# Split-fp32r chunk-state matmuls in the SSD scan: new operand tiles, shared scratch slots and a retimed PE weave

A Trainium2 kernel in Tile, reviewed for correctness before it was run.

## The reference

~~~python
import math
import jax
import jax.numpy as jnp
from jax import lax
import numpy as np
D_MODEL = 1024
BATCH = 1
SEQ = 512
DEPTH = 2
N_A_LAYERS = DEPTH // 2
N_B_LAYERS = DEPTH - N_A_LAYERS
SSM_EXPAND = 2
D_INNER = SSM_EXPAND * D_MODEL
SSM_HEAD_DIM = 64
SSM_HEADS = D_INNER // SSM_HEAD_DIM
SSM_GROUPS = 4
SSM_HEADS_PER_GROUP = SSM_HEADS // SSM_GROUPS
SSM_STATE = 128
SSM_CONV = 4
SSM_CHUNK = 128
SSM_CONV_DIM = D_INNER + 2 * SSM_GROUPS * SSM_STATE
SSM_IN_DIM = D_INNER + SSM_CONV_DIM + SSM_HEADS
ATT_HEAD_DIM = 64
ATT_HEADS = D_MODEL // (2 * ATT_HEAD_DIM)
ATT_V_DIM = 2 * ATT_HEAD_DIM
ATT_BLOCK = 128
K_DIM = ATT_HEADS * 2 * ATT_HEAD_DIM
V_TOTAL = ATT_HEADS * ATT_V_DIM
NUM_BUCKETS = 32
MAX_DISTANCE = 128
FFN_DIM = 256 * ((8 * D_MODEL // 3 + 255) // 256)
FFN_CONV = 3
EPS = 1e-6
kernel_name = 'yoco_mamba2_diffattn_convffn'
def rms_norm(x, g):
    xf = x.astype(jnp.float32)
    y = xf * lax.rsqrt(jnp.mean(xf * xf, axis=-1, keepdims=True) + EPS)
    return y.astype(x.dtype) * g
def causal_dwconv(u, w, b):
    k_w = w.shape[0]
    s = u.shape[1]
    up = jnp.pad(u, ((0, 0), (k_w - 1, 0), (0, 0)))
    y = up[:, 0:s] * w[0]
    for k in range(1, k_w):
        y = y + up[:, k:k + s] * w[k]
    return y + b
def segsum(a):
    t = a.shape[-1]
    cs = jnp.cumsum(a, axis=-1)
    d = cs[..., :, None] - cs[..., None, :]
    mask = jnp.tril(jnp.ones((t, t), dtype=bool))
    return jnp.where(mask, d, -jnp.inf)
def ssd_chunked(xdt, a, bm, cm):
    b, s, h, p = xdt.shape
    g, r, l = SSM_GROUPS, SSM_HEADS_PER_GROUP, SSM_CHUNK
    c = s // l
    xc = xdt.reshape(b, c, l, g, r, p)
    ac = a.reshape(b, c, l, g, r).transpose(0, 3, 4, 1, 2)
    bc = bm.reshape(b, c, l, g, SSM_STATE)
    cc = cm.reshape(b, c, l, g, SSM_STATE)
    a_cs = jnp.cumsum(ac, axis=-1)
    decay_in = jnp.exp(segsum(ac))
    cb = jnp.einsum('bclgn,bcsgn->bcgls', cc, bc)
    y_diag = jnp.einsum('bcgls,bgrcls,bcsgrp->bclgrp', cb, decay_in, xc)
    decay_states = jnp.exp(a_cs[..., -1:] - a_cs)
    states = jnp.einsum('bclgn,bgrcl,bclgrp->bcgrpn', bc, decay_states, xc)
    states0 = jnp.concatenate([jnp.zeros_like(states[:, :1]), states], axis=1)
    chunk_tot = jnp.pad(a_cs[..., -1], ((0, 0), (0, 0), (0, 0), (1, 0)))
    decay_chunk = jnp.exp(segsum(chunk_tot))
    new_states = jnp.einsum('bgrzc,bcgrpn->bzgrpn', decay_chunk, states0)
    states_in = new_states[:, :-1]
    y_off = jnp.einsum('bclgn,bcgrpn,bgrcl->bclgrp', cc, states_in, jnp.exp(a_cs))
    return (y_diag + y_off).reshape(b, s, h, p)
def mamba2_mixer(x, ln_g, in_w, conv_w, conv_b, dt_bias, a_log, d_skip, norm_g, out_w):
    b, s, _ = x.shape
    zxbcdt = rms_norm(x, ln_g) @ in_w
    z = zxbcdt[..., :D_INNER]
    xbc = zxbcdt[..., D_INNER:D_INNER + SSM_CONV_DIM]
    dt = zxbcdt[..., D_INNER + SSM_CONV_DIM:]
    xbc = jax.nn.silu(causal_dwconv(xbc, conv_w, conv_b))
    gn = SSM_GROUPS * SSM_STATE
    xs = xbc[..., :D_INNER].reshape(b, s, SSM_HEADS, SSM_HEAD_DIM)
    bm = xbc[..., D_INNER:D_INNER + gn].reshape(b, s, SSM_GROUPS, SSM_STATE)
    cm = xbc[..., D_INNER + gn:].reshape(b, s, SSM_GROUPS, SSM_STATE)
    dt = jax.nn.softplus(dt.astype(jnp.float32) + dt_bias.astype(jnp.float32))
    a = dt * (-jnp.exp(a_log.astype(jnp.float32)))
    xs32 = xs.astype(jnp.float32)
    y = ssd_chunked(xs32 * dt[..., None], a, bm.astype(jnp.float32), cm.astype(jnp.float32))
    y = y + xs32 * d_skip.astype(jnp.float32)[:, None]
    y = y.reshape(b, s, D_INNER) * jax.nn.silu(z.astype(jnp.float32))
    y = rms_norm(y.reshape(b, s, SSM_GROUPS, D_INNER // SSM_GROUPS),
                 norm_g.reshape(SSM_GROUPS, D_INNER // SSM_GROUPS)).reshape(b, s, D_INNER)
    return y @ out_w
def conv_ffn(x, ln_g, up_w, conv_w, conv_b, down_w):
    u = causal_dwconv(rms_norm(x, ln_g) @ up_w, conv_w, conv_b)
    gate, up = u[..., :FFN_DIM], u[..., FFN_DIM:]
    return (jax.nn.silu(gate) * up) @ down_w
def shared_kv(x, kv_ln_g, kv_w, k_norm_g):
    b, s, _ = x.shape
    kv = rms_norm(x, kv_ln_g) @ kv_w
    k = kv[..., :K_DIM].reshape(b, s, ATT_HEADS, 2, ATT_HEAD_DIM)
    v = kv[..., K_DIM:].reshape(b, s, ATT_HEADS, ATT_V_DIM)
    return rms_norm(k, k_norm_g), v
def t5_bucket(dist):
    n = jnp.maximum(dist, 0)
    max_exact = NUM_BUCKETS // 2
    nf = jnp.maximum(n, 1).astype(jnp.float32)
    large = max_exact + (jnp.log(nf / max_exact) / math.log(MAX_DISTANCE / max_exact)
                         * (NUM_BUCKETS - max_exact)).astype(jnp.int32)
    large = jnp.minimum(large, NUM_BUCKETS - 1)
    return jnp.where(n < max_exact, n, large)
def diff_attention(x, k, v, rel_bias, ln_g, q_w, q_norm_g, lam_vecs, subln_g, out_w, lam_init):
    b, s, _ = x.shape
    q = (rms_norm(x, ln_g) @ q_w).reshape(b, s, ATT_HEADS, 2, ATT_HEAD_DIM)
    q = rms_norm(q, q_norm_g)
    lv = lam_vecs.astype(jnp.float32)
    lam = jnp.exp(jnp.sum(lv[0] * lv[1])) - jnp.exp(jnp.sum(lv[2] * lv[3])) + lam_init
    scale = ATT_HEAD_DIM ** -0.5
    nb = s // ATT_BLOCK
    qb = q.reshape(b, nb, ATT_BLOCK, ATT_HEADS, 2, ATT_HEAD_DIM).transpose(1, 0, 2, 3, 4, 5)
    kpos = jnp.arange(s)
    def block(args):
        qblk, i = args
        qpos = i * ATT_BLOCK + jnp.arange(ATT_BLOCK)
        dist = qpos[:, None] - kpos[None, :]
        bias = rel_bias[t5_bucket(dist)].astype(jnp.float32).transpose(2, 0, 1)
        logits = jnp.einsum('bqhcd,bkhcd->bhcqk', qblk, k).astype(jnp.float32) * scale
        logits = logits + bias[None, :, None]
        logits = jnp.where(dist >= 0, logits, -jnp.inf)
        p = jax.nn.softmax(logits, axis=-1)
        attn = p[:, :, 0] - lam * p[:, :, 1]
        return jnp.einsum('bhqk,bkhd->bqhd', attn.astype(v.dtype), v)
    o = lax.map(block, (qb, jnp.arange(nb)))
    o = o.transpose(1, 0, 2, 3, 4).reshape(b, s, ATT_HEADS, ATT_V_DIM)
    o = rms_norm(o, subln_g) * (1.0 - lam_init)
    return o.reshape(b, s, V_TOTAL) @ out_w
def setup_inputs(seed: int = 0) -> dict:
    key = jax.random.key(seed)
    ks = jax.random.split(key, 32)
    f32 = jnp.float32
    def nrm(k, shape, scale):
        return jax.random.normal(k, shape, f32) * scale
    def gain(k, shape):
        return 1.0 + 0.02 * jax.random.normal(k, shape, f32)
    na, nb = N_A_LAYERS, N_B_LAYERS
    dt = jnp.exp(jax.random.uniform(ks[6], (na, SSM_HEADS), f32)
                 * (math.log(0.1) - math.log(0.001)) + math.log(0.001))
    return {
        'x': nrm(ks[0], (BATCH, SEQ, D_MODEL), 1.0),
        'ssm_ln_g': gain(ks[1], (na, D_MODEL)),
        'ssm_in_w': nrm(ks[2], (na, D_MODEL, SSM_IN_DIM), D_MODEL ** -0.5),
        'ssm_conv_w': nrm(ks[3], (na, SSM_CONV, SSM_CONV_DIM), SSM_CONV ** -0.5),
        'ssm_conv_b': nrm(ks[4], (na, SSM_CONV_DIM), 0.02),
        'ssm_dt_bias': dt + jnp.log(-jnp.expm1(-dt)),
        'ssm_a_log': jnp.log(jax.random.uniform(ks[7], (na, SSM_HEADS), f32, 1.0, 16.0)),
        'ssm_d': gain(ks[8], (na, SSM_HEADS)),
        'ssm_norm_g': gain(ks[9], (na, D_INNER)),
        'ssm_out_w': nrm(ks[10], (na, D_INNER, D_MODEL), D_INNER ** -0.5),
        'kv_ln_g': gain(ks[11], (D_MODEL,)),
        'kv_w': nrm(ks[12], (D_MODEL, K_DIM + V_TOTAL), D_MODEL ** -0.5),
        'k_norm_g': gain(ks[13], (ATT_HEAD_DIM,)),
        'rel_bias': nrm(ks[14], (NUM_BUCKETS, ATT_HEADS), 0.5),
        'attn_ln_g': gain(ks[15], (nb, D_MODEL)),
        'q_w': nrm(ks[16], (nb, D_MODEL, K_DIM), D_MODEL ** -0.5),
        'q_norm_g': gain(ks[17], (nb, ATT_HEAD_DIM)),
        'lam_vecs': nrm(ks[18], (nb, 4, ATT_HEAD_DIM), 0.1),
        'subln_g': gain(ks[19], (nb, ATT_V_DIM)),
        'attn_out_w': nrm(ks[20], (nb, V_TOTAL, D_MODEL), V_TOTAL ** -0.5),
        'ffn_ln_g': gain(ks[21], (DEPTH, D_MODEL)),
        'ffn_up_w': nrm(ks[22], (DEPTH, D_MODEL, 2 * FFN_DIM), D_MODEL ** -0.5),
        'ffn_conv_w': nrm(ks[23], (DEPTH, FFN_CONV, 2 * FFN_DIM), FFN_CONV ** -0.5),
        'ffn_conv_b': nrm(ks[24], (DEPTH, 2 * FFN_DIM), 0.02),
        'ffn_down_w': nrm(ks[25], (DEPTH, FFN_DIM, D_MODEL), FFN_DIM ** -0.5),
    }
def reference(x, ssm_ln_g, ssm_in_w, ssm_conv_w, ssm_conv_b, ssm_dt_bias, ssm_a_log, ssm_d,
              ssm_norm_g, ssm_out_w, kv_ln_g, kv_w, k_norm_g, rel_bias, attn_ln_g, q_w,
              q_norm_g, lam_vecs, subln_g, attn_out_w, ffn_ln_g, ffn_up_w, ffn_conv_w,
              ffn_conv_b, ffn_down_w):
    k_sh, v_sh = None, None
    for layer in range(DEPTH):
        if layer < N_A_LAYERS:
            i = layer
            mix = mamba2_mixer(x, ssm_ln_g[i], ssm_in_w[i], ssm_conv_w[i], ssm_conv_b[i],
                               ssm_dt_bias[i], ssm_a_log[i], ssm_d[i], ssm_norm_g[i],
                               ssm_out_w[i])
        else:
            j = layer - N_A_LAYERS
            if j == 0:
                k_sh, v_sh = shared_kv(x, kv_ln_g, kv_w, k_norm_g)
            lam_init = 0.8 - 0.6 * math.exp(-0.3 * layer)
            mix = diff_attention(x, k_sh, v_sh, rel_bias, attn_ln_g[j], q_w[j], q_norm_g[j],
                                 lam_vecs[j], subln_g[j], attn_out_w[j], lam_init)
        x = x + mix.astype(x.dtype)
        ff = conv_ffn(x, ffn_ln_g[layer], ffn_up_w[layer], ffn_conv_w[layer],
                      ffn_conv_b[layer], ffn_down_w[layer])
        x = x + ff.astype(x.dtype)
    return x
_drawn_inputs = setup_inputs
def setup_inputs(seed=0):
    import zlib
    import numpy as np
    out = dict(_drawn_inputs(seed))
    spreads = {}
    factors = {'ssm_d': 4.766,
     'ssm_norm_g': 3.038,
     'kv_ln_g': 4.692,
     'k_norm_g': 6.891,
     'attn_ln_g': 6.936,
     'q_norm_g': 6.978,
     'subln_g': 7.109,
     'ffn_ln_g': 3.266,
     'ffn_conv_b': 3.279}
    for name, (base, spread) in spreads.items():
        noise = np.random.default_rng([zlib.crc32(name.encode()), seed]).standard_normal(out[name].shape)
        drawn = base * np.exp(spread * noise) if base else spread * noise
        out[name] = jnp.asarray(drawn.astype(out[name].dtype))
    for name, factor in factors.items():
        out[name] = (out[name] * factor).astype(out[name].dtype)
    return out
~~~

## The kernel before

This version passed the check below.

Parts that the change does not touch are left out, as marked.

~~~python
import math
from contextlib import ExitStack, nullcontext
import numpy as np
import concourse.bass as bass
from concourse import mybir
from concourse._compat import with_exitstack
F32 = mybir.dt.float32
F32R = mybir.dt.float32r
I32 = mybir.dt.int32
AF = mybir.ActivationFunctionType
ALU = mybir.AluOpType
AX = mybir.AxisListType
PSUM = bass.MemoryType.PSUM
DRAM = bass.MemoryType.DRAM
P = 128
T = 512
D = 1024
KB = D // P
NT = T // P
DI = 2048
NG = 4
NH = 32
HPG = 8
CONV_DIM = 3072
FFN = 2816
NPAIR = FFN // P
HALF = 12
AH = 8
EPS = 1e-6
NEG = -1.0e30
LAM_INIT = 0.8 - 0.6 * math.exp(-0.3 * 1)
NBIAS = 640
@with_exitstack
def trunk_kernel(ctx: ExitStack, tc, x, ssm_ln_g, ssm_in_w, ssm_conv_w, ssm_conv_b, ssm_dt_bias,
# ... lines 35 to 39 left out
    cp = ctx.enter_context(tc.tile_pool(name="consts", bufs=1, side="right"))
    rp = ctx.enter_context(tc.tile_pool(name="residual", bufs=1, side="right"))
    wrp = ctx.enter_context(tc.tile_pool(name="raw", bufs=3, side="right"))
    gp = ctx.enter_context(tc.tile_pool(name="stream", bufs=1))
    wp = ctx.enter_context(tc.tile_pool(name="weights", bufs=3))
    pp = ctx.enter_context(tc.tile_pool(name="psum", bufs=4, space=PSUM))
    dp = ctx.enter_context(tc.tile_pool(name="scratch", bufs=1, space=DRAM))
    def mm_bank(name):
        return pp.tile([P, T], F32, tag="mm", name=name)
    def aux_bank(name):
        return pp.tile([P, T], F32, tag="aux", name=name)
    def w_cols(w, k0, nk, c0, ncol):
        return w[k0 * P:(k0 + nk) * P, c0:c0 + ncol].rearrange("(k p) c -> p k c", p=P), nk, ncol
    in_w, out_w = ssm_in_w[0], ssm_out_w[0]
    plan = []
    plan.append(("dt", *w_cols(in_w, 0, KB, DI + CONV_DIM, NH)))
    def in_chunk(col_block):
        return ("in%d" % col_block, *w_cols(in_w, 0, KB, col_block * P, P))
    def out_chunks(g):
        for c in range(4):
# ... lines 60 to 85 left out
    def tok_plan(key, w, c0, gcol):
        for k in range(0, KB, 2):
            plan.append(("%s_%d" % (key, k), *w_cols(w, k, 2, c0, 512), gcol + k))
    tok_plan("k0", kv_w, 0, 32)
    tok_plan("q0", q_w[0], 0, 40)
# ... lines 91 to 98 left out
    AHEAD = 2
# ... lines 100 to 102 left out
    class Weights:
        def __init__(self, i, behind=None):
            self.key, src, self.nk, self.ncol = plan[i][:4]
            self.gcol = plan[i][4] if len(plan[i]) > 4 else None
            self.n = self.nk * self.ncol
            self.raw = wrp.tile([P, 1024], F32, tag="raw", name="wr_" + self.key)
            if behind is not None:
                pin(act.activation(self.raw[:, 0:1], behind[:, 0:1], AF.Copy))
            sync.dma_start(self.cols(self.raw), src)
        def cols(self, t):
            return t[:, :self.n].rearrange("p (k c) -> p k c", k=self.nk)
        def high(self):
            self.wh = wp.tile([P, 1024], F32R, tag="wh", name="wh_" + self.key)
            self.wl = wp.tile([P, 1024], F32R, tag="wl", name="wl_" + self.key)
            return act.activation(self.wh[:, :self.n], self.raw[:, :self.n], AF.Copy)
        def low(self, eng=dve):
            ready.append((self.key, self.cols(self.wh), self.cols(self.wl)))
            return eng.tensor_tensor(out=self.wl[:, :self.n], in0=self.raw[:, :self.n],
                                     in1=self.wh[:, :self.n].bitcast(F32), op=ALU.subtract)
        def split(self):
            if self.gcol is None:
                self.high()
                self.low()
                return
            wh = self.wh = wp.tile([P, 1024], F32R, tag="wh", name="wh_" + self.key)
            wl = self.wl = wp.tile([P, 1024], F32R, tag="wl", name="wl_" + self.key)
            for k in range(self.nk):
                ks = slice(k * self.ncol, (k + 1) * self.ncol)
                g = c2[:, self.gcol + k:self.gcol + k + 1]
                act.activation(wh[:, ks], self.raw[:, ks], AF.Copy, scale=g)
                dve.scalar_tensor_tensor(out=wl[:, ks], in0=self.raw[:, ks], scalar=g,
                                         in1=wh[:, ks].bitcast(F32), op0=ALU.mult, op1=ALU.subtract)
            ready.append((self.key, self.cols(wh), self.cols(wl)))
        def both(self):
            self.w = wp.tile([P, 1024], F32R, tag="wh", name="w_" + self.key)
            wv = self.w[:, :2 * self.n].rearrange("p (k j c) -> p k j c", k=self.nk, j=2)
            pin(act.activation(wv[:, :, 0, :], self.cols(self.raw), AF.Copy))
            pin(dve.tensor_tensor(out=wv[:, :, 1, :], in0=self.cols(self.raw),
                                  in1=wv[:, :, 0, :].bitcast(F32), op=ALU.subtract))
            return wv
    pin = tc.keep_in_program_order
    def emit_chunk():
        i = state["next"]
        if i < len(plan):
            state["next"] = i + 1
            with tc.issue_after(state["rs"]) if i < 5 else nullcontext():
                Weights(i).split()
    def chunk(key):
        while state["next"] <= state["use"] + AHEAD and state["next"] < len(plan):
            emit_chunk()
        state["use"] += 1
        k, h, l = ready.pop(0)
        assert k == key, (k, key)
        return h, l
    def mm3(ps, wh, wl, xh, xl, start, stop):
        pe.matmul(ps, wh, xh, start=start, stop=False)
        pe.matmul(ps, wh, xl, start=False, stop=False)
        return pe.matmul(ps, wl, xh, start=False, stop=stop).ins
    ones = cp.tile([P, P], F32, name="ones")
    dve.memset(ones, 1.0)
    ident = cp.tile([P, P], F32, name="ident")
    pool.affine_select(out=ident, in_=ones, pattern=[[1, P]], compare_op=ALU.is_equal, fill=0.0,
                       base=0, channel_multiplier=-1)
    ut = cp.tile([P, P], F32, name="ut")
    pool.affine_select(out=ut, in_=ones, pattern=[[1, P]], compare_op=ALU.is_ge, fill=0.0,
                       base=0, channel_multiplier=-1)
    lt = cp.tile([P, P], F32, name="lt")
    pool.affine_select(out=lt, in_=ones, pattern=[[-1, P]], compare_op=ALU.is_gt, fill=0.0,
                       base=0, channel_multiplier=1)
    g1 = cp.tile([P, KB], F32, name="g1")
    rs = cp.tile([P, NT], F32, name="rs")
    xTt = rp.tile([P, KB, T], F32, name="xT")
    xT = [xTt[:, k, :] for k in range(KB)]
    xgh = [gp.tile([P, T], F32R, name="xgh%d" % k) for k in range(KB)]
    xgl = [gp.tile([P, T], F32R, name="xgl%d" % k) for k in range(KB)]
    c1 = cp.tile([P, P], F32, name="c1")
    c2 = cp.tile([P, 80], F32, name="c2")
    cf = [cp.tile([P, 176], F32, name="cf%d" % l) for l in range(2)]
    dtb = cp.tile([P, NH], F32, name="dtb")
    alog = cp.tile([P, NH], F32, name="alog")
    nlam = cp.tile([P, 2], F32, name="nlam")
    bp = ctx.enter_context(tc.tile_pool(name="between", bufs=1, side="right"))
    sf = bp.tile([P, 4, P], F32, tag="nsq", name="sf", bufs=2)
    s2t = bp.tile([P, T], F32, tag="nsq", name="s2t", bufs=2)
    st2, lamv, d2 = s2t[:80, 0:P], s2t[:, P:3 * P].rearrange("p (a b) -> p a b", a=4), s2t[:, 384:386]
    def param(dst, src, n):
        ps = aux_bank("pst")
        pe.transpose(ps[:, :n], src, ident[:n, :n])
        act.activation(dst, ps[:, :n], AF.Copy)
    def rsqrt(v, pl, name, shape, n):
        m = pl.tile(shape, F32, tag="rs_m", name="rsm_" + name, bufs=2)
        t = pl.tile(shape, F32, tag="rs_t", name="rst_" + name, bufs=2)
# ... lines 195 to 199 left out
        for _ in range(3):
            dve.tensor_tensor(out=t, in0=v, in1=v, op=ALU.mult)
            dve.scalar_tensor_tensor(out=t, in0=t, scalar=-0.5, in1=m, op0=ALU.mult, op1=ALU.mult)
            last = dve.scalar_tensor_tensor(out=v, in0=t, scalar=1.5, in1=v, op0=ALU.add, op1=ALU.mult)
        return last.ins
    with tc.tile_pool(name="ph0", bufs=1) as p0:
        xt = [p0.tile([P, D], F32, name="xt%d" % b) for b in range(NT)]
        st0 = p0.tile([KB, P], F32, name="st0")
        st1 = p0.tile([120, P], F32, name="st1")
# ... lines 209 to 213 left out
        xgo = p0.tile([P, 1], F32, name="xgo")
# ... lines 215 to 225 left out
        for _ in range(10):
            pe.matmul(warm[:, :P], ones, ones, start=True, stop=True)
        ps = aux_bank("pst")
        pe.transpose(ps[:, :KB], st0, ident[:KB, :KB])
        dve.tensor_copy(g1, ps[:, :KB])
        sq = p0.tile([P, D], F32, name="xsq")
# ... lines 232 to 235 left out
        def high(k):
            pin(act.activation(xgh[k], pss[k], AF.Copy, scale=g1[:, k:k + 1]))
        def low(k):
            pin(dve.scalar_tensor_tensor(out=xgl[k], in0=pss[k], scalar=g1[:, k:k + 1],
                                         in1=xgh[k].bitcast(F32), op0=ALU.mult, op1=ALU.subtract))
        def keep(k):
            if k % 2:
                pin(dve.tensor_copy(xT[k], pss[k]))
            else:
                pin(act.activation(xT[k], pss[k], AF.Copy))
        def dt_part(k):
            both = lambda: pin(pe.matmul(ps_dt[:2 * NH, :], wdt[:, k].rearrange("p j c -> p (j c)"), xgh[k],
                                         start=(k == 0), stop=(k == KB - 1)))
            if k < KB - 1:
                both()
            pin(pe.matmul(ps_dt[:NH, :], wdt[:, k, 0, :], xgl[k], start=False, stop=False))
            if k == KB - 1:
                both()
# ... lines 254 to 258 left out
        c1_ = Weights(2, xt[3])
        pss = [(mm_bank if k >= 4 else aux_bank)("xgt%d" % k) for k in range(6)]
        for b in range(NT):
            for k in range(6):
# ... lines 263 to 344 left out
    def params_b():
# ... lines 346 to 348 left out
        le = cp.tile([P, 2], F32, name="le")
# ... lines 350 to 352 left out
        pin(act.activation(le, le, AF.Exp))
        dve.tensor_tensor(out=nlam[:, 1:2], in0=le[:, 1:2], in1=le[:, 0:1], op=ALU.subtract)
        dve.tensor_scalar(out=nlam[:, 1:2], in0=nlam[:, 1:2], scalar1=-LAM_INIT, scalar2=None, op0=ALU.add)
    def scaled(k, gcol):
        if gcol is None:
            act.activation(xgh[k], xT[k], AF.Copy)
            dve.tensor_tensor(out=xgl[k], in0=xT[k], in1=xgh[k].bitcast(F32), op=ALU.subtract)
            return
        g = c2[:, gcol + k:gcol + k + 1]
        act.activation(xgh[k], xT[k], AF.Copy, scale=g)
        dve.scalar_tensor_tensor(out=xgl[k], in0=xT[k], scalar=g, in1=xgh[k].bitcast(F32),
                                 op0=ALU.mult, op1=ALU.subtract)
    def rsqrt_act(v, pl, name, shape, n):
        m = pl.tile(shape, F32, tag="rs_m", name="rsm_" + name, bufs=2)
        t = pl.tile(shape, F32, tag="rs_t", name="rst_" + name, bufs=2)
# ... lines 368 to 373 left out
    def token_rsqrt(acc, pl, name, n):
# ... lines 375 to 377 left out
        r = pl.tile([P, NT], F32, tag="tr", name="tr_" + name, bufs=2)
        dve.reduce_sum(r, ps.rearrange("p (b t) -> p b t", b=NT), axis=AX.X)
        rsqrt(r, pl, name, [P, NT], n)
        return r
    def along_tokens(r, name):
        ps = aux_bank("al_" + name)
        for b in range(NT):
            pe.transpose(ps[:, b * P:(b + 1) * P], r[:, b:b + 1].to_broadcast([P, P]), ident)
        return ps
    def run(gen):
        for _ in gen:
            pass
    def lead_in(main, fill, num):
        left = True
        while left:
            next(main)
            for _ in range(num):
                left = left and next(fill, run) is not run
    def weave(main, fill, num, den):
        owed = 0
# ... lines 398 to 406 left out
    class Norm:
        def __init__(self, pl, name):
            self.pl, self.name = pl, name
            self.acc = pl.tile([P, T], F32, tag="nacc", name="nacc_" + name)
        def add(self, k):
            if k == 0:
                act.activation(self.acc, xT[k], AF.Square)
                return
            sq = self.pl.tile([P, T], F32, tag="nsq", name="nsq_%s%d" % (self.name, k), bufs=2)
            act.activation(sq, xT[k], AF.Square)
            (dve if k == KB - 1 else pool).tensor_tensor(out=self.acc, in0=self.acc, in1=sq, op=ALU.add)
        def row(self, col):
            ps = along_tokens(col, "n" + self.name)
            r = self.pl.tile([P, T], F32, tag="nr", name="nr_" + self.name)
            act.activation(r, ps, AF.Copy)
            return r
        def col(self):
            return token_rsqrt(self.acc, self.pl, "n" + self.name, D)
    def add_to_stream(k, ps, gcol, norm):
        dve.tensor_tensor(out=xT[k], in0=ps, in1=xT[k], op=ALU.add)
# ... lines 427 to 429 left out
    with tc.tile_pool(name="ssm_y", bufs=1) as yp, tc.tile_pool(name="ssm", bufs=1) as sp:
        def in_block(key):
            wh, wl = chunk(key)
            if key in ("in32", "in36"):
                return ps_b0 if key == "in32" else ps_b1
            ps = mm_bank("ps_" + key)
            for k in range(KB):
                state["last"] = mm3(ps, wh[:, k, :], wl[:, k, :], xgh[k], xgl[k], k == 0, k == KB - 1)
            return ps
        def conv_block(j, key, dst):
            ps = in_block(key)
            u = sp.tile([P, T], F32, tag="u", name="u%d" % j, bufs=2)
            dve.tensor_tensor(out=u, in0=ps, in1=rr[0], op=ALU.mult)
            w = lambda t: c1[:, t * 24 + j:t * 24 + j + 1]
            tmp = sp.tile([P, T], F32, tag="ctmp", name="ctmp%d" % j, bufs=2)
            act.activation(tmp, u, AF.Identity, bias=c1[:, 96 + j:97 + j], scale=w(3))
# ... lines 446 to 449 left out
        rr = [bp.tile([P, T], F32, tag="nr", name="nr_x")]
        with tc.issue_after(b1_end.ins):
            act.activation(rr[0], along_tokens(rs, "x"), AF.Copy)
        dtT = sp.tile([P, T], F32, tag="ctmp", name="dtT", bufs=2)[:2 * NH, :]
        act.activation(dtT, ps_dt[:2 * NH, :], AF.Copy)
        ps = aux_bank("ps_dtt")
        with tc.issue_after(b1_end.ins):
            for c in range(NT):
                pe.transpose(ps[:, c * 2 * NH:(c + 1) * 2 * NH], dtT[:, c * P:(c + 1) * P],
                             ident[:2 * NH, :2 * NH])
        dt = sp.tile([P, NT * NH], F32, name="dt")
        s_ = sp.tile([P, NT * NH], F32, name="sp_s")
        s2 = sp.tile([P, NT * NH], F32, name="sp_s2")
        po = sp.tile([P, NT * NH], F32, name="sp_p")
        v4 = lambda a: a.rearrange("p (c h) -> p c h", c=NT)
        pv = ps[:, :2 * NT * NH].rearrange("p (c j h) -> p c j h", c=NT, j=2)
        dve.tensor_copy(v4(dt), pv[:, :, 0, :])
        dve.tensor_tensor(out=v4(dt), in0=pv[:, :, 1, :], in1=v4(dt), op=ALU.add)
        dve.tensor_tensor(out=v4(dt), in0=v4(dt), in1=rs.unsqueeze(2).to_broadcast([P, NT, NH]), op=ALU.mult)
        dve.tensor_tensor(out=v4(dt), in0=v4(dt),
                          in1=dtb.unsqueeze(1).to_broadcast([P, NT, NH]), op=ALU.add)
        dve.scalar_tensor_tensor(out=po, in0=dt, scalar=-1.0, in1=dt, op0=ALU.mult, op1=ALU.max)
        act.activation(s_, po, AF.Exp, scale=-1.0)
        dve.tensor_scalar(out=po, in0=s_, scalar1=2.0, scalar2=None, op0=ALU.add)
        dve.reciprocal(po, po)
        dve.tensor_tensor(out=s_, in0=s_, in1=po, op=ALU.mult)
        dve.tensor_tensor(out=s2, in0=s_, in1=s_, op=ALU.mult)
        dve.tensor_scalar(out=po, in0=s2, scalar1=1.0 / 15, scalar2=None, op0=ALU.mult)
        for n in (13, 11, 9, 7, 5, 3):
            dve.scalar_tensor_tensor(out=po, in0=po, scalar=1.0 / n, in1=s2, op0=ALU.add, op1=ALU.mult)
        dve.scalar_tensor_tensor(out=po, in0=po, scalar=1.0, in1=s_, op0=ALU.add, op1=ALU.mult)
        dve.tensor_scalar(out=dt, in0=dt, scalar1=0.0, scalar2=None, op0=ALU.max)
        dve.scalar_tensor_tensor(out=dt, in0=po, scalar=2.0, in1=dt, op0=ALU.mult, op1=ALU.add)
        A = sp.tile([P, NT * NH], F32, name="A")
        tc.keep_in_program_order(act.activation(alog, alog, AF.Exp))
        dve.scalar_tensor_tensor(out=v4(A), in0=v4(dt), scalar=-1.0,
                                 in1=alog.unsqueeze(1).to_broadcast([P, NT, NH]),
                                 op0=ALU.mult, op1=ALU.mult)
        ps = aux_bank("ps_dec")
        pe.matmul(ps[:, 0:P], lt, A, start=True, stop=True)
        pe.matmul(ps[:, P:2 * P], ut, A, start=True, stop=True)
        pe.matmul(ps[:, 2 * P:3 * P], ones, A, start=True, stop=True)
        dec = sp.tile([P, 3 * P], F32, name="dec")
        act.activation(dec, ps[:, :3 * P], AF.Exp)
        dl, et = dec[:, 0:P], dec[:, 2 * P:3 * P]
        dve.tensor_tensor(out=dl, in0=dl, in1=dt, op=ALU.mult)
        split = lambda a: a.rearrange("p (i b j) -> p i j b", b=4, j=2)
        rows = lambda a: a.rearrange("p (i j b) -> p i j b", j=2, b=4)
        cum = sp.tile([P, 2, P], F32, name="cum")
        ncum = sp.tile([P, P], F32, name="ncum")
        dve.tensor_scalar(out=ncum, in0=ps[:, P:2 * P], scalar1=-1.0, scalar2=None, op0=ALU.mult)
        dve.tensor_copy(rows(cum[:, 0, :]), split(ps[:, P:2 * P]))
        dve.tensor_copy(rows(cum[:, 1, :]), split(dec[:, P:2 * P]))
        ps = aux_bank("ps_cum")
        cumT = sp.tile([P, 2, P], F32, name="cumT")
        cumd = [dp.tile([NT * NG, HPG * P], F32, name="cumd%d" % i) for i in range(2)]
        for i in range(2):
            pe.transpose(ps[:, i * P:(i + 1) * P], cum[:, i, :], ident)
            dve.tensor_copy(cumT[:, i, :], ps[:, i * P:(i + 1) * P])
            pool.dma_start(cumd[i].rearrange("i (q t) -> (i q) t", t=P), cumT[:, i, :])
        fl = lambda a: a.rearrange("p a b -> p (a b)")
        byh = lambda a: a.rearrange("p (h q) -> p h q", h=HPG)
        class Chunk:
            def __init__(self, g, c, bT, cT, xs, prev):
                self.g, self.c, self.bT, self.cT, self.xs, self.prev = g, c, bT, cT, xs, prev
                self.hh = slice(c * NH + g * HPG, c * NH + (g + 1) * HPG)
                self.cs = slice(c * P, (c + 1) * P)
                self.tag = "%d_%d" % (g, c)
            def per_head(self, cols):
                return cols[:, self.hh].unsqueeze(2).to_broadcast([P, HPG, 64])
            def fetch(self):
                i = self.c * NG + self.g
                self.m = sp.tile([P, HPG, P], F32, tag="m", name="m" + self.tag, bufs=4)
                pool.dma_start(self.m, cumd[0][i].partition_broadcast(P))
                if self.c:
                    self.er = sp.tile([P, 4, P], F32, tag="er", name="er" + self.tag, bufs=2)
# ... lines 526 to 528 left out
            def decays(self):
                pool.affine_select(out=self.m, in_=self.m, pattern=[[0, HPG], [1, P]], compare_op=ALU.is_ge,
                                   fill=NEG, base=0, channel_multiplier=-1)
                for h in range(HPG):
                    v = self.m[:, 4 * (h % 2) + h // 2, :]
                    col = self.hh.start + h
                    act.activation(v, v, AF.Exp, bias=ncum[:, col:col + 1])
            def masked(self):
                cs = self.cs
                ps = aux_bank("cb" + self.tag)
                pe.matmul(ps[:, :P], self.bT[:, cs], self.cT[:, cs], start=True, stop=True)
                dve.tensor_tensor(out=self.m, in0=self.m, in1=ps[:, :P].unsqueeze(1).to_broadcast([P, HPG, P]),
                                  op=ALU.mult)
            def tokens(self):
                tag, cs = self.tag, self.cs
                ps = aux_bank("xs" + tag)
                for b in range(4):
                    pe.transpose(ps[:, b * P:(b + 1) * P], self.xs[:, b, cs], ident)
                if self.c < NT - 1:
                    self.xe = sp.tile([P, HPG, 64], F32, tag="xe", name="xe" + tag, bufs=2)
                    dve.tensor_tensor(out=self.xe, in0=byh(ps), in1=self.per_head(dl), op=ALU.mult)
                self.xd = sp.tile([P, HPG, 64], F32, tag="xd", name="xd" + tag, bufs=2)
                dve.tensor_tensor(out=self.xd, in0=byh(ps), in1=self.per_head(dt), op=ALU.mult)
            def turned(self):
                tag = self.tag
                ps = aux_bank("bt" + tag)
                pe.transpose(ps[:, :P], self.bT[:, self.cs], ident)
                self.bt = sp.tile([P, P], F32, tag="bt", name="bt" + tag, bufs=2)
                act.activation(self.bt, ps[:, :P], AF.Copy)
            def preceding(self):
                tag, c = self.tag, self.c
                if c:
                    ps = aux_bank("yo" + tag)
                    for b in range(4):
                        pe.matmul(ps[:, b * P:(b + 1) * P], fl(self.prev.S[:, 2 * b:2 * b + 2, :]),
                                  self.cT[:, self.cs], start=True, stop=True)
                    dve.tensor_tensor(out=fl(self.er), in0=ps, in1=fl(self.er), op=ALU.mult)
            def states(self):
                tag, c = self.tag, self.c
                if c < NT - 1:
                    ps = aux_bank("st" + tag)
                    pe.matmul(ps, self.bt, fl(self.xe), start=True, stop=True)
                    self.S = sp.tile([P, HPG, 64], F32, tag="S", name="S" + tag, bufs=2)
                    if c == 0:
                        act.activation(fl(self.S), ps, AF.Copy)
                    else:
                        dve.tensor_tensor(out=self.S, in0=self.prev.S, in1=self.per_head(et), op=ALU.mult)
                        dve.tensor_tensor(out=self.S, in0=byh(ps), in1=self.S, op=ALU.add)
            def products(self):
                ps = self.y = aux_bank("y" + self.tag)
                for b in range(4):
                    o = ps[:, b * P:(b + 1) * P]
                    for j in range(2):
                        pe.matmul(o[64 * j:64 * (j + 1), :], self.xd[:, 2 * b + j, :], self.m[:, 4 * j + b, :],
                                  start=True, stop=True)
            def outputs(self):
                g, c, cs = self.g, self.c, self.cs
# ... lines 586 to 592 left out
        def out_proj(g, yh, yl, norm):
            for c in range(4):
                wh, wl = chunk("out%d_%d" % (g, c))
                for i in range(2):
                    m = 2 * c + i
                    ps = mm_bank("ps_o%d_%d" % (g, m))
                    for k in range(4):
                        state["last"] = mm3(ps, wh[:, k, i * P:(i + 1) * P], wl[:, k, i * P:(i + 1) * P],
                                            yh[k], yl[k], k == 0, k == 3)
                    add_to_stream(m, ps, 16, norm)
                    yield
        def z_blocks(g, zs):
            for b in range(4):
                ps = in_block("in%d" % (4 * g + b))
                z = sp.tile([P, T], F32, tag="z", name="z%d_%d" % (g, b), bufs=4)
# ... lines 608 to 611 left out
        def z_steps(g, zs):
            for b in range(4):
                wh, wl = chunk("in%d" % (4 * g + b))
                ps = mm_bank("ps_in%d" % (4 * g + b))
                for k in range(KB):
                    state["last"] = mm3(ps, wh[:, k, :], wl[:, k, :], xgh[k], xgl[k], k == 0, k == KB - 1)
                    if k == KB - 1:
                        z = sp.tile([P, T], F32, tag="z", name="z%d_%d" % (g, b), bufs=4)
# ... lines 620 to 623 left out
        def chunks(g, bT, cT, xs):
            cs = []
            for c in range(NT):
                cs.append(Chunk(g, c, bT, cT, xs, cs[-1] if cs else None))
            return cs
        def scan(cs):
            for t in range(NT + 1):
                if t < NT:
                    cs[t].tokens()
                    if t < NT - 1:
                        cs[t].turned()
                    cs[t].masked()
                if t == 0:
                    cs[2].decays()
                    cs[3].decays()
                if t:
                    cs[t - 1].preceding()
                    cs[t - 1].states()
                    cs[t - 1].products()
                    cs[t - 1].outputs()
                yield
        def woven(cs, g, zs):
            def pair(a, b):
                a.products()
                b.products()
                a.outputs()
                b.outputs()
            a, b, c, d = cs
            at = {0: (a.turned, b.turned, c.decays), 1: (a.masked, b.masked, d.decays),
                  10: (a.tokens,), 11: (b.tokens,), 13: (a.states,), 15: (b.preceding, b.states),
                  16: (lambda: pair(a, b), c.turned, c.masked), 18: (c.tokens,), 19: (c.preceding, d.tokens),
                  20: (d.masked,), 21: (c.states,), 24: (d.preceding,), 25: (lambda: pair(c, d),)}
            with tc.manual_schedule(engines={mybir.EngineType.PE}):
                behind = 5 if g == 1 else 0
                for n, _ in enumerate(z_steps(g, zs)):
                    for f in at.get(n - behind, ()):
                        f()
        def normed(g, xs, rt):
            with tc.issue_after(state["last"]):
                r = along_tokens(rt, "g%d" % g)
            yh, yl = [], []
            for b in range(4):
                h = yp.tile([P, T], F32R, tag="yh", name="yh%d_%d" % (g, b), bufs=5)
                l = yp.tile([P, T], F32R, tag="yl", name="yl%d_%d" % (g, b), bufs=5)
                dve.scalar_tensor_tensor(out=xs[b], in0=xs[b], scalar=c2[:, 4 * g + b:4 * g + b + 1],
                                         in1=r, op0=ALU.mult, op1=ALU.mult)
                act.activation(h, xs[b], AF.Copy)
                dve.tensor_tensor(out=l, in0=xs[b], in1=h.bitcast(F32), op=ALU.subtract)
                yh.append(h)
                yl.append(l)
            return yh, yl
        prev = None
        norm = Norm(bp, "f0")
        for g in range(NG):
            bT = sp.tile([P, T], F32, tag="bT", name="bT%d" % g, bufs=2)
            cT = sp.tile([P, T], F32, tag="cT", name="cT%d" % g, bufs=2)
            xs_ = sp.tile([P, 4, T], F32, tag="xs", name="xs%d" % g, bufs=2)
# ... lines 681 to 695 left out
            if g:
                woven(cs, g, zs)
            else:
                weave(scan(cs), z_blocks(g, zs), 2, 3)
            acc = None
            for b in range(4):
                dve.tensor_tensor(out=xs[b], in0=xs[b], in1=zs[b], op=ALU.mult)
                sq = sp.tile([P, T], F32, tag="gsq", name="gsq%d_%d" % (g, b), bufs=2)
# ... lines 704 to 706 left out
                else:
                    a2 = sp.tile([P, T], F32, tag="gacc", name="gacc%d_%d" % (g, b), bufs=2)
                    (pool if b == 1 and g else dve).tensor_tensor(out=a2, in0=acc, in1=sq, op=ALU.add)
                    acc = a2
            factor = lambda: token_rsqrt(acc, sp, "g%d" % g, 512)
            if g == 0:
                params_b()
                todo = g, xs, factor()
            elif g < NG - 1:
                run(out_proj(g - 1, *prev, None))
                todo = g, xs, factor()
            else:
                op = out_proj(g - 1, *prev, None)
                for _ in range(3):
# ... lines 721 to 727 left out
    def ffn(l, norm, bp, gnext, nnext):
        with tc.tile_pool(name="ffn_h%d" % l, bufs=1) as hp, tc.tile_pool(name="ffn%d" % l, bufs=1) as fp:
            rr = []
            def products(j, p, c=None):
                key = "%s%d_%d" % ("gu"[j], l, p)
                wh, wl = chunk(key)
                ps = mm_bank("ps_" + key)
                for k in range(KB):
                    last = mm3(ps, wh[:, k, :], wl[:, k, :], xgh[k], xgl[k], k == 0, k == KB - 1)
                    if c is not None and k == KB - 2:
                        with tc.issue_after(last):
                            rr.append(norm.row(c))
                return ps
            def taps(j, p, ps):
                key = "%s%d_%d" % ("gu"[j], l, p)
                r = rr[0]
                col = lambda t: cf[l][:, 88 * j + 22 * t + p:88 * j + 22 * t + p + 1]
                u = fp.tile([P, T], F32, tag="u", name="u" + key, bufs=3)
                v = fp.tile([P, T], F32, tag="v%d" % j, name="v" + key, bufs=3)
                if nnext is None and key in ("g1_1", "u1_1"):
                    residual(j)
                dve.tensor_tensor(out=u, in0=ps, in1=r, op=ALU.mult)
                act.activation(v, u, AF.Identity, bias=col(3), scale=col(2))
                for s in range(1, 3):
                    dve.scalar_tensor_tensor(out=v[:, s:], in0=u[:, :T - s], scalar=col(2 - s),
                                             in1=v[:, s:], op0=ALU.mult, op1=ALU.add)
                return v
            if nnext is None:
                xr = fp.tile([P, NT, D], F32, name="xr")
            def residual(j):
                for b in range(2 * j, 2 * j + 2):
                    for c in range(2):
                        pt = aux_bank("xr%d_%d" % (b, c))
                        for m in range(4):
                            pe.transpose(pt[:, m * P:(m + 1) * P], xT[4 * c + m][:, b * P:(b + 1) * P], ident)
                        act.activation(xr[:, b, c * 512:(c + 1) * 512], pt, AF.Copy)
            def down_tokens(p0, n, hh, hl, last):
                for c in range(2):
# ... lines 766 to 799 left out
            for p0, p1 in ((0, HALF), (HALF, NPAIR)):
                last = p1 == NPAIR
                hh, hl = [], []
                for p in range(p0, p1):
# ... lines 804 to 811 left out
                    h = hp.tile([P, T], F32R, tag="hh", name="hh%d_%d" % (l, p), bufs=HALF + 1)
                    w = hp.tile([P, T], F32R, tag="hl", name="hl%d_%d" % (l, p), bufs=HALF + 1)
# ... lines 814 to 836 left out
    with tc.tile_pool(name="att_o", bufs=1) as op_, tc.tile_pool(name="att", bufs=1) as ap:
        rts = []
        late = []
        rb = ap.tile([AH, 32], F32, name="rb")
        bd = dp.tile([AH, NBIAS], F32, name="bd")
        pool.dma_start(rb, rel_bias.rearrange("b h -> h b"))
        hb = NBIAS // 2
        for i in range(2):
            bv = ap.tile([AH, hb], F32, tag="p1", name="bv%d" % i, bufs=3)
# ... lines 846 to 853 left out
        kT = [ap.tile([P, 4, T], F32, name="kT%d" % i) for i in range(2)]
        qT = [ap.tile([P, 4, T], F32, name="qT%d" % i) for i in range(2)]
        vt = [ap.tile([P, D], F32, name="vt%d" % b) for b in range(NT)]
# ... lines 857 to 879 left out
        def qk(key, dst, gcol, where):
            kn, ss = [], ap.tile([P, NT, 8], F32, tag="qss", name="ss" + key, bufs=2)
            def evac(b, ps, rt):
                t = ap.tile([P, T], F32, tag="kn", name="kn%s_%d" % (key, b), bufs=4)
                s = ap.tile([P, T], F32, tag="ksq", name="ksq%s_%d" % (key, b), bufs=1)
# ... lines 885 to 890 left out
            for b in range(NT):
                v = kn[b].rearrange("p (a q) -> p a q", a=8)
                dve.tensor_tensor(out=v, in0=v, in1=ss[:, b, :].unsqueeze(2).to_broadcast([P, 8, 64]),
                                  op=ALU.mult)
            def turned(bs):
                for b in bs:
                    ps = aux_bank("kt%s_%d" % (key, b))
# ... lines 898 to 907 left out
        PARTS = ((0, 1), (2,), (3,))
        fl = lambda a: a.rearrange("p a b -> p (a b)")
        class Unit:
# ... lines 911 to 916 left out
            def logits(self):
                h, tag, st = self.h, self.tag, self.st
                if self.part == 0:
                    st["tb"] = ap.tile([P, T], F32, tag="tb", name="tb%d" % h, bufs=2)
                    tr = ap.tile([P, T], F32, tag="tr", name="tr%d" % h, bufs=1)
# ... lines 922 to 925 left out
                mx = ap.tile([P, k, 2], F32, tag="mx%d" % k, name="mx" + tag, bufs=3)
                self.sm = ap.tile([P, k, 2], F32, tag="sm%d" % k, name="sm" + tag, bufs=3)
                self.p = [ap.tile([P, T], F32, tag="p%d" % m, name="lg%s_%d" % (tag, m), bufs=3)
# ... lines 929 to 951 left out
            def weigh(self):
                sm, p = self.sm, self.p
                k = len(self.ii)
                rc = self.rc = ap.tile([P, k, 2], F32, tag="rc%d" % k, name="rc" + self.tag, bufs=4)
# ... lines 956 to 963 left out
            def turn(self):
                tag = self.tag
                self.at = ap.tile([P, T], F32, tag="at", name="at" + tag, bufs=2)
# ... lines 967 to 970 left out
            def values(self):
                h = self.h
                if self.part == 0:
                    self.st["ot"] = ap.tile([P, NT, P], F32, tag="ot", name="ot%d" % h, bufs=2)
# ... lines 975 to 983 left out
        def normed_out(h, st):
            ot = st["ot"]
            sq = ap.tile([P, T], F32, tag="ksq", name="osq%d" % h, bufs=1)
            so = ap.tile([P, NT], F32, tag="so", name="so%d" % h, bufs=2)
# ... lines 988 to 991 left out
        def turned_out(h, st):
# ... lines 993 to 996 left out
            oh_ = op_.tile([P, T], F32R, tag="oh", name="oh%d" % h, bufs=6)
            ol_ = op_.tile([P, T], F32R, tag="ol", name="ol%d" % h, bufs=6)
# ... lines 999 to 1129 left out
_INS = ['x', 'ssm_ln_g', 'ssm_in_w', 'ssm_conv_w', 'ssm_conv_b', 'ssm_dt_bias', 'ssm_a_log', 'ssm_d',
# ... lines 1131 to 1133 left out
def kernel(**inputs):
# ... lines 1135 to 1139 left out
    def add(name, a):
        arrays[name] = a
        args.append(nc.dram_tensor(name, a.shape, mybir.dt.from_np(a.dtype), kind="ExternalInput").ap())
    for name in _INS:
        add("in_%s_dram" % name, np.ascontiguousarray(inputs[name]))
    args.append(nc.dram_tensor("out_0_dram", (1, T, D), F32, kind="ExternalOutput").ap())
# ... lines 1146 to 1150 left out
~~~

## The change

For groups 1 to 3 the chunk-state product `bt.T @ xe` moves from one fp32 matmul to three fp32r matmuls on high and low halves, as the projections already do. The halves are made in `tokens` and `turned`, and `mm3_low_last` takes the late `xel` operand last. To pay for the extra SBUF, the early dt scratch moves into an `xd` slot, and `cum` and `cumT` move into the `S` slots. The hand-written PE schedule in `woven` is shifted so that the longer operand preparation has time to finish.

~~~diff
--- before.py
+++ after.py
@@ -157,8 +157,12 @@
     def mm3(ps, wh, wl, xh, xl, start, stop):
         pe.matmul(ps, wh, xh, start=start, stop=False)
         pe.matmul(ps, wh, xl, start=False, stop=False)
         return pe.matmul(ps, wl, xh, start=False, stop=stop).ins
+    def mm3_low_last(ps, wh, wl, xh, xl):
+        pe.matmul(ps, wh, xh, start=True, stop=False)
+        pe.matmul(ps, wl, xh, start=False, stop=False)
+        pe.matmul(ps, wh, xl, start=False, stop=True)
     ones = cp.tile([P, P], F32, name="ones")
     dve.memset(ones, 1.0)
     ident = cp.tile([P, P], F32, name="ident")
     pool.affine_select(out=ident, in_=ones, pattern=[[1, P]], compare_op=ALU.is_equal, fill=0.0,
@@ -457,11 +461,10 @@
             for c in range(NT):
                 pe.transpose(ps[:, c * 2 * NH:(c + 1) * 2 * NH], dtT[:, c * P:(c + 1) * P],
                              ident[:2 * NH, :2 * NH])
         dt = sp.tile([P, NT * NH], F32, name="dt")
-        s_ = sp.tile([P, NT * NH], F32, name="sp_s")
-        s2 = sp.tile([P, NT * NH], F32, name="sp_s2")
-        po = sp.tile([P, NT * NH], F32, name="sp_p")
+        early = sp.tile([P, HPG, 64], F32, tag="xd", name="early", bufs=2).rearrange("p a b -> p (a b)")
+        s_, s2, po, A = [early[:, i * P:(i + 1) * P] for i in range(4)]
         v4 = lambda a: a.rearrange("p (c h) -> p c h", c=NT)
         pv = ps[:, :2 * NT * NH].rearrange("p (c j h) -> p c j h", c=NT, j=2)
         dve.tensor_copy(v4(dt), pv[:, :, 0, :])
         dve.tensor_tensor(out=v4(dt), in0=pv[:, :, 1, :], in1=v4(dt), op=ALU.add)
@@ -479,9 +482,8 @@
             dve.scalar_tensor_tensor(out=po, in0=po, scalar=1.0 / n, in1=s2, op0=ALU.add, op1=ALU.mult)
         dve.scalar_tensor_tensor(out=po, in0=po, scalar=1.0, in1=s_, op0=ALU.add, op1=ALU.mult)
         dve.tensor_scalar(out=dt, in0=dt, scalar1=0.0, scalar2=None, op0=ALU.max)
         dve.scalar_tensor_tensor(out=dt, in0=po, scalar=2.0, in1=dt, op0=ALU.mult, op1=ALU.add)
-        A = sp.tile([P, NT * NH], F32, name="A")
         tc.keep_in_program_order(act.activation(alog, alog, AF.Exp))
         dve.scalar_tensor_tensor(out=v4(A), in0=v4(dt), scalar=-1.0,
                                  in1=alog.unsqueeze(1).to_broadcast([P, NT, NH]),
                                  op0=ALU.mult, op1=ALU.mult)
@@ -494,15 +496,17 @@
         dl, et = dec[:, 0:P], dec[:, 2 * P:3 * P]
         dve.tensor_tensor(out=dl, in0=dl, in1=dt, op=ALU.mult)
         split = lambda a: a.rearrange("p (i b j) -> p i j b", b=4, j=2)
         rows = lambda a: a.rearrange("p (i j b) -> p i j b", j=2, b=4)
-        cum = sp.tile([P, 2, P], F32, name="cum")
+        cum = sp.tile([P, HPG, 64], F32, tag="S", name="cum", bufs=2)
+        cum = cum.rearrange("p a b -> p (a b)")[:, :2 * P].rearrange("p (i t) -> p i t", i=2)
         ncum = sp.tile([P, P], F32, name="ncum")
         dve.tensor_scalar(out=ncum, in0=ps[:, P:2 * P], scalar1=-1.0, scalar2=None, op0=ALU.mult)
         dve.tensor_copy(rows(cum[:, 0, :]), split(ps[:, P:2 * P]))
         dve.tensor_copy(rows(cum[:, 1, :]), split(dec[:, P:2 * P]))
         ps = aux_bank("ps_cum")
-        cumT = sp.tile([P, 2, P], F32, name="cumT")
+        cumT = sp.tile([P, HPG, 64], F32, tag="S", name="cumT", bufs=2)
+        cumT = cumT.rearrange("p a b -> p (a b)")[:, :2 * P].rearrange("p (i t) -> p i t", i=2)
         cumd = [dp.tile([NT * NG, HPG * P], F32, name="cumd%d" % i) for i in range(2)]
         for i in range(2):
             pe.transpose(ps[:, i * P:(i + 1) * P], cum[:, i, :], ident)
             dve.tensor_copy(cumT[:, i, :], ps[:, i * P:(i + 1) * P])
@@ -544,18 +548,30 @@
                 ps = aux_bank("xs" + tag)
                 for b in range(4):
                     pe.transpose(ps[:, b * P:(b + 1) * P], self.xs[:, b, cs], ident)
                 if self.c < NT - 1:
-                    self.xe = sp.tile([P, HPG, 64], F32, tag="xe", name="xe" + tag, bufs=2)
+                    self.xe = sp.tile([P, HPG, 64], F32, tag="xe", name="xe" + tag, bufs=3)
                     dve.tensor_tensor(out=self.xe, in0=byh(ps), in1=self.per_head(dl), op=ALU.mult)
+                    if self.g:
+                        self.xeh = sp.tile([P, HPG, 64], F32R, tag="xeh", name="xeh" + tag, bufs=2)
+                        act.activation(fl(self.xeh), fl(self.xe), AF.Copy)
                 self.xd = sp.tile([P, HPG, 64], F32, tag="xd", name="xd" + tag, bufs=2)
                 dve.tensor_tensor(out=self.xd, in0=byh(ps), in1=self.per_head(dt), op=ALU.mult)
+                if self.g and self.c < NT - 1:
+                    self.xel = sp.tile([P, HPG, 64], F32R, tag="xe", name="xel" + tag, bufs=3)
+                    dve.tensor_tensor(out=fl(self.xel), in0=fl(self.xe), in1=fl(self.xeh).bitcast(F32),
+                                      op=ALU.subtract)
             def turned(self):
                 tag = self.tag
                 ps = aux_bank("bt" + tag)
                 pe.transpose(ps[:, :P], self.bT[:, self.cs], ident)
-                self.bt = sp.tile([P, P], F32, tag="bt", name="bt" + tag, bufs=2)
-                act.activation(self.bt, ps[:, :P], AF.Copy)
+                self.bt = sp.tile([P, 2, P], F32R if self.g else F32, tag="bt", name="bt" + tag, bufs=2)
+                if self.g == 0:
+                    act.activation(self.bt[:, 0], ps[:, :P], AF.Copy)
+                    return
+                act.activation(self.bt[:, 0], ps[:, :P], AF.Copy)
+                dve.tensor_tensor(out=self.bt[:, 1], in0=ps[:, :P], in1=self.bt[:, 0].bitcast(F32),
+                                  op=ALU.subtract)
             def preceding(self):
                 tag, c = self.tag, self.c
                 if c:
                     ps = aux_bank("yo" + tag)
@@ -566,9 +582,12 @@
             def states(self):
                 tag, c = self.tag, self.c
                 if c < NT - 1:
                     ps = aux_bank("st" + tag)
-                    pe.matmul(ps, self.bt, fl(self.xe), start=True, stop=True)
+                    if self.g:
+                        mm3_low_last(ps, self.bt[:, 0], self.bt[:, 1], fl(self.xeh), fl(self.xel))
+                    else:
+                        pe.matmul(ps, self.bt[:, 0], fl(self.xe), start=True, stop=True)
                     self.S = sp.tile([P, HPG, 64], F32, tag="S", name="S" + tag, bufs=2)
                     if c == 0:
                         act.activation(fl(self.S), ps, AF.Copy)
                     else:
@@ -649,11 +668,11 @@
                 a.outputs()
                 b.outputs()
             a, b, c, d = cs
             at = {0: (a.turned, b.turned, c.decays), 1: (a.masked, b.masked, d.decays),
-                  10: (a.tokens,), 11: (b.tokens,), 13: (a.states,), 15: (b.preceding, b.states),
-                  16: (lambda: pair(a, b), c.turned, c.masked), 18: (c.tokens,), 19: (c.preceding, d.tokens),
-                  20: (d.masked,), 21: (c.states,), 24: (d.preceding,), 25: (lambda: pair(c, d),)}
+                  10: (a.tokens,), 11: (b.tokens,), 15: (a.states,), 17: (b.preceding, b.states),
+                  18: (lambda: pair(a, b), c.turned, c.masked), 19: (c.tokens,), 21: (c.preceding, d.tokens),
+                  22: (d.masked,), 24: (c.states,), 26: (d.preceding,), 27: (lambda: pair(c, d),)}
             with tc.manual_schedule(engines={mybir.EngineType.PE}):
                 behind = 5 if g == 1 else 0
                 for n, _ in enumerate(z_steps(g, zs)):
                     for f in at.get(n - behind, ()):
~~~

## The check

The check is the build for the chip, then a run in the instruction-level simulator with its race detector on. The run must end, and the outputs must be finite and agree with the reference within bounds. The ways it can end:

A. it passes
B. a data race: two accesses to the same memory (SBUF, PSUM or DRAM) that nothing orders, a PSUM bank conflict among them
C. a semaphore race: a wait that different increments can meet, or an increment or clear that is not ordered with a wait and can change what the wait sees
D. deadlock or hang: instructions wait on each other for ever, whether the build finds the cycle, the simulator stops, or the run times out
E. NaN or inf turns up in an output or on the way
F. wrong values: finite, but they differ from the reference by more than the check allows
G. a read of memory that was never written or still holds another tile's data, or an access out of bounds
H. the build refuses the kernel: no space, an operand or instruction that the hardware rules do not allow, or a check of the builder such as low-precision accumulation
I. the chip stops the program with an error

## The review, before the run

**Schedule table in `woven` (least trust).** The table's functions run only from this loop:

`for n, _ in enumerate(z_steps(g, zs)): for f in at.get(n - behind, ()): f()`

`z_steps` walks 4 weight blocks of `KB = 8` steps. Its yield is in the omitted tail. The old table used separate keys up to 25, so the yield must be per `k`, which gives 32 trips with `n` from 0 to 31.

With `behind = 5 if g == 1 else 0`, group 1 looks up keys from -5 to 26. The old last key, 25, ran at n = 30. The new last key is `27: (lambda: pair(c, d),)`, which would need n = 32. `26: (d.preceding,)` lands exactly on n = 31. Nothing after the loop drains the leftover entries; `normed` follows directly.

So for g = 1, `c.products`, `d.products`, `c.outputs` and `d.outputs` are never emitted. Groups 2 and 3 have `behind = 0` and reach key 27.

**Consequence.** `Chunk.xs` is the conv output tile. The omitted `outputs` body appears to fold `y`, the `er` term and the D skip into it in place. For group 1, tokens 256 to 511, `xs` would keep plain conv values. They are written and finite, so neither NaN nor an unwritten read follows.

The next code multiplies `xs[b]` by `zs[b]` and norms it. The norm hides much of the missing common D factor, but not the missing scan result. A quarter of the inner channels on half the tokens is wrong. That error passes into the residual and then into attention, whose q and k gains are near 7. A kernel that splits fp32 into high and low halves is unlikely to have bounds that loose.

**Slots of `xe` (3).** The order is xe_a, xel_a, xe_b, xel_b, xe_c, xel_c. xel_b takes xe_a's slot after `xeh` and `xel` have read it. xe_c takes xe_b's slot. xel_c takes xel_a's slot after `a.states` at 15, before `c.tokens` at 19. No cycle.

**`xeh` and `bt` (2 each).** The third tile of each waits for `a.states` at 15. `c.turned` is at 18 and `c.tokens` at 19. Safe.

**`xd` (2).** `early` holds one slot until the `ps_dec` matmuls read `A`; those precede any `xd` write, through `dl`. `pair(a, b)` at 18 precedes `c.tokens` at 19. The unread xd_c and xd_d of group 1 can be released after their writes.

**`S` (2).** `cum` is released after its transposes and `cumT` after its DMAs. S_c reuses S_a after `b.preceding` at 17. Safe.

**PSUM.** `mm3_low_last` has one start and one stop on a single bank and a full 512-column output. PE order is manual, and each aux bank is drained by DVE or ACT work that needs no later PE instruction. Tile orders the accesses.

**Operands.** `bt[:, 0]` and `bt[:, 1]` are [128,128] F32R, and `fl(xeh)` and `fl(xel)` are [128,512] F32R. Each is rounded by its ACT or DVE writer. Group 0 stays fp32 on both sides. The subtract in `turned` has only one PSUM input.

**Aliases.** `s_, s2, po, A` are four disjoint 128-column quarters of 512. `cum` uses 256 of 512 columns.

**Space.** The change adds 2 KiB (`xe`), 4 KiB (`xeh`) and 1 KiB (`bt`), and saves 2 KiB plus 2 KiB: net +3 KiB per partition. Counting the visible pools gives about 207.4 KiB, against the roughly 208 KiB the Trainium skill's SBUF page leaves after DMA scratch. It is tight, and omitted lines could hold another tile, but the savings look sized to fit.

**Numerics of the split.** Dropping only low times low matches `mm3` elsewhere and is safe.

Chances: A 6%, B 1%, C 1%, D 3%, E 2%, F 79%, G 1%, H 6%, I 1%.

Forecast: F

## The result

The version gave wrong values.

~~~text
output 0 (1, 512, 1024): relative error 2.179e-01 (under 2e-2 is asked for); farthest at (0, 511, 684): -18.073528289794922 for -43.36153030395508
~~~

## Why

The fault is that the last entry of the retimed PE table falls off the end of the loop that plays it, in group 1 only.

The lines are these:

`22: (d.masked,), 24: (c.states,), 26: (d.preceding,), 27: (lambda: pair(c, d),)}`

`behind = 5 if g == 1 else 0`

`for n, _ in enumerate(z_steps(g, zs)):` with `for f in at.get(n - behind, ()):`

`z_steps` runs `for b in range(4)` around `for k in range(KB)`, with `KB = D // P = 8`. With one yield per `k`, that is 32 trips, and `n` runs from 0 to 31. The line with the yield is left out. The version before the change passed with its last key at 25, which in group 1 needs n = 25 + 5 = 30, so at least 31 trips must exist.

In group 1 the lookup key is `n - 5`, so it goes from -5 to 26. Key 26 is found on the last trip, n = 31, and `d.preceding` is emitted. Key 27 would need n = 32, which never comes. `at.get` returns an empty tuple for any key without an entry, but nothing reports an entry that was never looked up, and no line after the loop plays what is left. Groups 2 and 3 have `behind = 0` and reach key 27 at n = 27. Group 0 goes through `scan` and does not use the table.

So `pair(c, d)` is not emitted for group 1: no `products` and no `outputs` for chunks 2 and 3, tokens 256 to 511. Those instructions are absent from the program, so nothing waits for them and the run ends normally. The next visible code reads the tile whole: `dve.tensor_tensor(out=xs[b], in0=xs[b], in1=zs[b], op=ALU.mult)`. The tiles hold written, finite values, so neither NaN nor an unwritten read arises. Group 1's 512 of 2048 inner channels go on without the scan result for half the tokens, through the norm, the output projection and all that follows.

The message agrees. The relative error is 2.179e-01 where under 2e-2 is asked for, and the farthest element is at token 511, inside chunk 3. The model is causal, so damage to tokens 256 to 511 can reach only outputs at those positions. One reported element cannot show that the earlier tokens are right.

A small repair is to keep every key of the table at 26 or below, for example by replacing the last two entries with `26: (d.preceding, lambda: pair(c, d))` (not run). In group 1 both then run at n = 31, in the same order as before. This cures the cause, since the missing instructions are emitted again. An alternative is to play the leftover entries after the loop (not run). An assertion that the largest key plus `behind` is below the trip count would only expose the fault.

Nothing points to the other parts of the change: the `early` scratch in an `xd` slot, `cum` and `cumT` in `S` slots, the `xeh`/`xel` split, the two-part `bt`, and `mm3_low_last`. No isolating run clears them, so a second, smaller error in the split is not excluded. The body of `outputs` is also left out, so exactly what the affected `xs` columns lack is inferred from the names.

## On a chip

A chip would give the same kind of wrong result and report nothing, because the missing matmuls and updates are absent from the instruction stream. This rests on the Python loop and table in the code; no run on a chip is shown.

## The review in hindsight

The review was right, in cause and in letter. The deciding step was to set the largest key plus the offset against the trip count: "The new last key is `27: (lambda: pair(c, d),)`, which would need n = 32", with n ending at 31. It drew the per-`k` yield from the old table's keys and noted that nothing plays the leftover entries. It also followed the dropped work to finite values in `xs`, which separated F from E and G.

One detail is loose. It says "S_c reuses S_a after `b.preceding` at 17", but `b.states`, in the same trip, also reads `self.prev.S` in its DVE multiply, so that is the last reader of S_a. The conclusion stands, since `c.states` comes at 24.

## What to carry to other kernels

When a hand-written schedule is a table looked up by loop counter, check the largest key plus every offset against the last trip, separately for each variant of the loop. A lookup with an empty default drops a late entry silently: here the build passed, the run ended, and it was the comparison of values that showed it. When such entries are moved later, add a check that every entry was played.
